# A change to a kernel

A Trainium2 kernel in raw Bass. Each change is traced through the code before it is run; then its result is given, and at the end why.

## The inputs

From the reference program:

~~~python
D_MODEL = 1024
BATCH = 1
SEQ = 512
DEPTH = 1
CHUNK = 64
N_META = 16
Q_BLOCK = 128
HEAD_DIM = 64
ROPE_DIM = HEAD_DIM // 4
ROPE_THETA = 500000.0
SB_HEADS = 8
DSA_HEADS = 8
KV_LATENT = 128
NOPE_DIM = HEAD_DIM - ROPE_DIM
IDX_HEADS = 8
IDX_DIM = 64
TOPK_MAX = 256
N_GROUPS = 4
EXP_PER_GROUP = 8
N_EXPERTS = N_GROUPS * EXP_PER_GROUP
TOP_E = 2
D_EXPERT = 512
EXPERT_BLOCK = 128
NORM_EPS = 1e-6
SB_W = SB_HEADS * HEAD_DIM
DSA_W = DSA_HEADS * HEAD_DIM
SPLITS = (SB_W, SB_W, SB_W, DSA_W, KV_LATENT, ROPE_DIM, IDX_HEADS * IDX_DIM, IDX_DIM, IDX_HEADS, D_MODEL, D_MODEL)
IN_WIDTH = 3 * SB_W + DSA_W + KV_LATENT + ROPE_DIM + IDX_HEADS * IDX_DIM + IDX_DIM + IDX_HEADS + 2 * D_MODEL
D_MIX = D_MODEL
CONV_CH = D_MIX // 2
CONV_GROUPS = 8
CONV_K = 3
N_HEADS = 8
N_KV_HEADS = 2
ATTN_WIDTH = N_HEADS * HEAD_DIM
KV_WIDTH = N_KV_HEADS * HEAD_DIM
IN_WIDTH_2 = 3 * CONV_CH + ATTN_WIDTH + 2 * KV_WIDTH
WINDOW = 128
BLOCK = 128
N_BUCKETS = 32
MAX_DISTANCE = 128
def setup_inputs(seed=0):
    out = dict(first_inputs(seed))
    for name, value in second_inputs(seed + 1).items():
        if name != "x":
            out[name + "_2"] = value
    return out
def setup_inputs(seed=0):
    import zlib
    import numpy as np
    out = dict(_drawn_inputs(seed))
    spreads = {}
    factors = {'b_group': 2.943,
     'b_router': 2.982,
     'q_norm_g_2': 4.786,
     'k_norm_g_2': 4.656,
     'sinks_2': 200.0}
    for name, (base, spread) in spreads.items():
        noise = np.random.default_rng([zlib.crc32(name.encode()), seed]).standard_normal(out[name].shape)
        drawn = base * np.exp(spread * noise) if base else spread * noise
        out[name] = jnp.asarray(drawn.astype(out[name].dtype))
    for name, factor in factors.items():
        out[name] = (out[name] * factor).astype(out[name].dtype)
    return out
~~~

## The kernel

This version passes the check below. Parts that the changes do not touch are left out, as marked.

~~~python
import numpy as np
import concourse.bass as bass
from concourse import mybir
from concourse.alu_op_type import AluOpType as ALU
from contextlib import ExitStack
from functools import partial
F32 = mybir.dt.float32
F32R = mybir.dt.float32r
U32 = mybir.dt.uint32
I32 = mybir.dt.int32
F16 = mybir.dt.float16
ACT = mybir.ActivationFunctionType
# ... lines 13 to 20 left out
        self.sem, self.by, self.n, self.at, self.total = sem, by, 0, {}, None
# ... lines 22 to 40 left out
    def then_inc(self, sem, value):
        return self
# ... lines 43 to 47 left out
    def wait_ge(self, sem, value):
        if value > self.seen.get(id(sem), 0):
            self.seen[id(sem)] = value
            if not self.counting:
                self.eng.wait_ge(sem, value)
# ... lines 53 to 88 left out
ARENA = 53200
RING = 4096
O_TEMP = 16384
# ... lines 92 to 103 left out
class Stage:
    def __init__(self, counter, name, engines):
        has = engines.split()
        self.pe = counter(name + "_pe") if "pe" in has else None
        self.ac = counter(name + "_act") if "ac" in has else None
        self.dv = counter(name + "_dve") if "dv" in has else None
        self.po = counter(name + "_pool") if "po" in has else None
# ... lines 111 to 120 left out
def build(nc, A, ctx):
    with nc.sbuf_tensor("arena", [128, ARENA], F32) as AR:
# ... lines 123 to 131 left out
    def alias(off, words):
        if (off, words) not in names:
            with ExitStack() as before:
                if off:
                    before.enter_context(nc.sbuf_tensor(f"before_{off}_{words}", [128, off], F32))
                with nc.sbuf_tensor(f"rounded_{off}_{words}", [128, words], F32R) as r:
# ... lines 138 to 141 left out
    def at(off, n):
        return AR[:, off:off + n]
    def at3(off, a, b):
        return AR[:, off:off + a * b].rearrange("p (a b) -> p a b", a=a)
    def short(off, n):
        return AR[:, off:off + n // 2].bitcast(F16)
# ... lines 148 to 171 left out
    o = O_TEMP
# ... lines 173 to 194 left out
    SQ = at3(O_TEMP + 8 * TK, 8, TK)
# ... lines 196 to 210 left out
    d_index_rows, d_query_rows = dma_counter("index_rows"), dma_counter("query_rows")
# ... lines 212 to 214 left out
        sp.dma_start(out=at(off, src.shape[1] if len(src.shape) == 2 else 4096), in_=src).then_inc(*ring[slot](*name))
    FULL, XONLY = halves(TK), [(0, T)]
    def inputs_sp(sp):
        sp.dma_start(out=MT, in_=A["metaT"]).then_inc(*d_gain())
        sp.dma_start(out=VEC, in_=A["vec"]).then_inc(*d_gain())
# ... lines 220 to 222 left out
        sp.dma_start(out=at(0, 1024), in_=A["wp1"][0][:, 0:1024]).then_inc(*d_block())
        sp.dma_start(out=CST[:, 0:C_ONE], in_=A["cst"][:, 0:C_ONE]).then_inc(*d_in())
        sp.dma_start(out=CST[:, C_NEG:C_N], in_=A["cst"][:, C_NEG:C_N]).then_inc(*d_in())
        sp.dma_start(out=at(1024, 3072), in_=A["wp1"][0][:, 1024:4096]).then_inc(*ring[0]("wp1", 0))
        fetch(sp, 1, RING, A["wp1"][1], "wp1", 1)
        sp.dma_start(out=COS, in_=A["cos"]).then_inc(*d_tab())
        sp.dma_start(out=SIN, in_=A["sin"]).then_inc(*d_tab())
        sp.dma_start(out=WUK, in_=A["wukT"]).then_inc(*d_tab())
        sp.dma_start(out=WUV, in_=A["wuv"]).then_inc(*d_tab())
# ... lines 232 to 258 left out
    def norm1_dv(dv):
# ... lines 260 to 265 left out
        for k in range(8):
            dv.wait_ge(*N1.ac["upper", k])
            dv.scalar_tensor_tensor(u_part(k, 1), XT[:, k, :], gain(k), u_part(k, 0).bitcast(F32), ALU.mult, ALU.subtract).then_inc(
                *N1.dv("lower", k))
# ... lines 270 to 307 left out
    def proj_sp(sp):
        sp.wait_ge(*P.dv["split", 3])
        fetch(sp, 0, 0, A["wp1"][2], "wp1", 2)
        sp.wait_ge(*P.dv["split", 7])
        fetch(sp, 1, RING, A["wp1"][3], "wp1", 3)
        sp.wait_ge(*P.dv["split", 11])
# ... lines 314 to 317 left out
        sp.wait_ge(*P.dv["split", 15])
# ... lines 319 to 322 left out
        sp.wait_ge(*P.dv["split", 17])
# ... lines 324 to 330 left out
        sp.dma_start(out=KID[64:128, :], in_=KIX[0:64, :]).then_inc(*d_rot())
# ... lines 332 to 340 left out
    def split_upper(ac, i):
        raw, there = proj_raw(i)
        ac.wait_ge(*there)
        if i >= 3:
            ac.wait_ge(*P.pe["chunk", i - 3])
        ac.activation(parts(WSP1[i % 3], 8)[:, 0], raw, ACT.Copy).then_inc(*P.ac("split", i))
    def split_lower(dv, i):
        raw, there = proj_raw(i)
        v = parts(WSP1[i % 3], 8)
        dv.wait_ge(*there)
        dv.wait_ge(*P.ac["split", i])
        dv.tensor_tensor(v[:, 1], raw, v[:, 0].bitcast(F32), ALU.subtract).then_inc(*P.dv("split", i))
    def proj_pe(pe):
# ... lines 354 to 358 left out
        def project(j, b, hs, base):
            pe.wait_ge(*P.dv["split", j])
            claim(*range(b, b + len(hs)))
            w = parts(WSP1[j % 3], 8)
            for i, (a, n) in enumerate(hs):
                for k in range(8):
                    pe.wait_ge(*N1.dv["lower", k])
# ... lines 366 to 496 left out
            dv.tensor_tensor(t2, PS[:, b, :], si, ALU.mult).then_inc(*P.dv(name, "read"))
# ... lines 498 to 594 left out
    U_LO = [alias(O_TEMP + 2 * TK * y, 2 * TK)[:, :].rearrange("p (k t) -> p k t", k=2)[:, :, META:TK] for y in range(4)]
# ... lines 596 to 611 left out
    def gate_lower(po, i):
        for half in range(2):
            po.wait_ge(*D.ac["upper", i, half])
            po.tensor_tensor(gate_lo(i, half), gate_raw(i, half), GATE_HI[i % 3][half].bitcast(F32), ALU.subtract).then_inc(
                *D.po("lower", i, half))
# ... lines 617 to 693 left out
        ac.activation(e, e, ACT.Exp, scale=-1.0).then_inc(*S.ac())
        ac.wait_ge(*S.ac.now())
        ac.activation(e, e, ACT.Ln, bias=1.0).then_inc(*S.ac(*name))
# ... lines 697 to 742 left out
    def stick_dv(dv):
        for h in range(8):
# ... lines 745 to 752 left out
            if h in (1, 2, 3, 4):
                y = h - 1
                dv.wait_ge(*S.ac["u", y])
                dv.tensor_tensor(U_LO[y], UT[:, 2 * y:2 * y + 2, META:TK],
                                 U_HI[y].bitcast(F32), ALU.subtract).then_inc(*S.dv("u", y))
# ... lines 758 to 766 left out
        po.affine_select(out=x, in_=x, pattern=[[1, 128]], compare_op=ALU.is_gt, fill=0.0,
                         base=0, channel_multiplier=-1).then_inc(*S.po(*name))
# ... lines 769 to 781 left out
    OLAT = at3(O_TEMP + 8 * TK, 8, T)
    YB = QI
    o_va = O_TEMP + 8 * TK + 4 * TK + 4 * T
# ... lines 785 to 805 left out
        sp.dma_start(out=XT[:, :, META:TK], in_=A["xT"].rearrange("(k p) t -> p k t", p=128)).then_inc(*d_x2())
        wait_all(sp, D)
    def sparse_pe(pe):
# ... lines 809 to 814 left out
        def gate():
# ... lines 816 to 818 left out
            for k in range(8):
                pe.wait_ge(*D.po["lower", i, k // 4])
# ... lines 821 to 826 left out
        def index(n):
            nk, np_, w = keys_of(n)
            for j in range(4):
                for i in range(np_):
                    for x in range(2):
                        p0, b = 64 * x, 2 * x + i
                        claim(b)
                        ins = pe.matmul(PS[:, b, 0:w], QI[p0:p0 + 64, j, 128 * n:128 * n + 128],
                                        (KID if x else KIX)[p0:p0 + 64, i * w:i * w + w], True, True)
                        if i == np_ - 1:
                            ins.then_inc(*D.pe("index", n, 2 * j + x))
                        bank[b] = D.ac["index", n, 2 * j + x]
# ... lines 839 to 869 left out
        index(0)
        gate()
        gate()
        for n in range(4):
            if n < 3:
                index(n + 1)
# ... lines 876 to 889 left out
    def sparse_ac(ac):
# ... lines 891 to 898 left out
        def index(n):
            nk, np_, w = keys_of(n)
            for h in range(8):
                b = 2 * (h % 2)
                if n or h > 1:
                    ac.wait_ge(*(D.dv["score", n, h - 2] if h > 1 else D.dv["score", n - 1, h + 6]))
                ac.wait_ge(*D.pe["index", n, h])
                ac.activation(RS[h % 2][:, 0:nk].rearrange("p (a b) -> p a b", a=np_), PS[:, b:b + np_, 0:w], ACT.Relu).then_inc(
                    *D.ac("index", n, h))
        gate_upper(ac, 1)
        index(0)
# ... lines 910 to 912 left out
        before = None
        for n in range(4):
            nk, _, _ = keys_of(n)
            if n < 3:
                index(n + 1)
# ... lines 918 to 945 left out
    def sparse_dv(dv):
# ... lines 947 to 949 left out
        def scores(n):
            sc = SCM[n % 2]
            for h in range(8):
                dv.wait_ge(*D.ac["index", n, h])
# ... lines 954 to 981 left out
        before = None
# ... lines 983 to 1016 left out
    def sparse_po(po):
        made = [1]
        def lower(count):
# ... lines 1020 to 1023 left out
        lower(16)
        wait_all(po, D)
    U = Stage(counter, "up", "pe ac dv")
    o = O_TEMP + 8 * TK
    ZT = [at3(o + 1024 * i, 2, T) for i in range(2)]; o += 2048
    YR = [[alias(x + 2048 * i, 2048) for i in range(2)] for x in (O_TEMP, o)]; o += 4096
# ... lines 1030 to 1032 left out
    assert o_qi + 4 * T + 4096 <= O_TEMP + 21904
# ... lines 1034 to 1045 left out
    def rows_lower(dv, x, i):
        v = parts(YR[x][i], 2)
        dv.wait_ge(*U.ac["y", x, i])
        dv.tensor_tensor(v[:, 1], Y2[x][:, 2 * i:2 * i + 2, :], v[:, 0].bitcast(F32), ALU.subtract).then_inc(*U.dv("y", x, i))
    def split_up(ac, i):
        raw, there, kk = up_raw(i)
        ac.wait_ge(*there)
# ... lines 1053 to 1055 left out
    def split_rest(dv, i):
        raw, there, kk = up_raw(i)
        v = parts(WSPU[i % 4], kk)
        dv.wait_ge(*there)
        dv.wait_ge(*U.ac["w", i])
        dv.tensor_tensor(v[:, 1], raw, v[:, 0].bitcast(F32), ALU.subtract).then_inc(*U.dv("w", i))
# ... lines 1062 to 1064 left out
        sp.dma_start(out=WGR[:, :, 0:36], in_=A["wgr"].rearrange("p (k e) -> p k e", k=8)).then_inc(*d_rt())
        sp.dma_start(out=BGR, in_=A["bgr"]).then_inc(*d_rt())
        sp.dma_start(out=SNK, in_=A["snk"]).then_inc(*d_rt())
        sp.dma_start(out=RB8[0:32, :], in_=A["relb"]).then_inc(*d_rt())
        sp.dma_start(out=HOT[0:32, :], in_=A["hot"]).then_inc(*d_rt())
        sp.dma_start(out=GFF, in_=A["gffn"]).then_inc(*d_rt())
# ... lines 1071 to 1144 left out
    def up_dv(dv):
# ... lines 1146 to 1152 left out
        for m in range(4):
# ... lines 1154 to 1167 left out
            dv.tensor_tensor(v[:, 1], ZT[m % 2], v[:, 0].bitcast(F32), ALU.subtract).then_inc(*U.dv("zr", m))
# ... lines 1169 to 1181 left out
    o = O_TEMP + 2 * RING
# ... lines 1183 to 1238 left out
    PLACES = [(5, O_TEMP + RING), (4, O_TEMP), (1, RING), (7, o_free), (0, 0), (2, 2 * RING), (3, 3 * RING), (6, o_w2x), (8, o_utok)]
# ... lines 1240 to 1245 left out
        sp.dma_start(out=at(off, 4096), in_=A[MATS[i % 3]][i // 3].rearrange(ROWS_IN[i % 3], p=128)).then_inc(
            *ring[s]("expert", i))
# ... lines 1248 to 1268 left out
    def route_pe(pe):
# ... lines 1270 to 1296 left out
        ins.then_inc(*R.pe("index"))
# ... lines 1298 to 1325 left out
    def route_dv(dv):
# ... lines 1327 to 1388 left out
        dv.tensor_tensor(XD, XP, XD, ALU.subtract).then_inc(*R.dv())
# ... lines 1390 to 1405 left out
        dv.tensor_tensor(RBASE, rows, RTM, ALU.subtract).then_inc(*R.dv())
# ... lines 1407 to 1414 left out
        dv.wait_ge(*R.pe["index"])
# ... lines 1416 to 1422 left out
        for i in range(2):
            dv.tensor_copy(XI[64 * i:64 * i + 64, :].bitcast(U32), FILL[64 * i:64 * i + 64, i:32:2]).then_inc(
                *(R.dv("index") if i else R.dv()))
# ... lines 1426 to 1428 left out
        dv.tensor_copy(YI.bitcast(U32), FILL[:, NS:2 * NS]).then_inc(*R.dv("y index"))
# ... lines 1430 to 1433 left out
        dv.tensor_tensor(GF, EV[:, :, 1], EV[:, :, 0], ALU.subtract).then_inc(*R.dv("gap"))
# ... lines 1435 to 1453 left out
        po.indirect_dma_start(out=XR[g % 2], out_offset=None, in_=xu,
                              in_offset=bass.IndirectOffsetOnAxis(ap=XI[:, g:g + 1].bitcast(U32), axis=0),
                              bounds_check=T - 1, oob_is_err=False).then_inc(*d_x[g % 2]("x", g))
    def store_y(po, s, x, inc):
        po.indirect_dma_start(out=yb, out_offset=bass.IndirectOffsetOnAxis(ap=YI[:, s:s + 1].bitcast(U32), axis=0),
                              in_=YS[x], in_offset=None, bounds_check=4 * T + 127, oob_is_err=False).then_inc(*inc)
    def route_po(po):
# ... lines 1461 to 1466 left out
        po.wait_ge(*R.dv["index"])
# ... lines 1468 to 1748 left out
        sp.dma_start(out=rs, in_=RSC).then_inc(*d_bias("rs"))
# ... lines 1750 to 1759 left out
    o = O_TEMP
# ... lines 1761 to 1770 left out
    assert o >= O_TEMP + 16384
    BI = at3(o, 8, 256); o += 2048
    RSC = AR[0:8, o:o + 384]; o += 384
# ... lines 1774 to 1842 left out
    def final_dv(dv, ahead):
        def own():
            dv.wait_ge(*FN.dv.now())
        def rest(k):
            v = parts(HNR[k // 2], 2)
            dv.wait_ge(*F.ac["hn", k])
            dv.scalar_tensor_tensor(v[:, 1, k % 2, :], HNF[:, k, :], MOD[:, k:k + 1], v[:, 0, k % 2, :].bitcast(F32),
                                    ALU.add, ALU.subtract).then_inc(*F.dv("hn", k))
# ... lines 1851 to 1891 left out
    def splits_ac(ac):
        made = [0]
        def ahead(j):
            while made[0] < min(j, 26):
                i = made[0]
                made[0] += 1
                raw, there = mix_raw(i)
                ac.wait_ge(*there)
# ... lines 1900 to 1903 left out
    def splits_dv(dv):
        made = [0]
        def ahead(j):
            while made[0] < min(j, 26):
                i = made[0]
                made[0] += 1
                raw, there = mix_raw(i)
                v = parts(WSPF[i % 4], 8)
                dv.wait_ge(*there)
                dv.wait_ge(*F.ac["w", i])
                dv.tensor_tensor(v[:, 1], raw, v[:, 0].bitcast(F32), ALU.subtract).then_inc(*F.dv("w", i))
# ... lines 1915 to 1920 left out
    def mix_pe(pe):
        final_pe(pe)
        before = [None] * 8
# ... lines 1924 to 1926 left out
        def product(j, b, ks, rows, there):
            w = parts(WSPF[j % 4], 8)
            for k in ks:
                pe.wait_ge(*there(k))
# ... lines 1931 to 2041 left out
        def there(k):
            return F.dv["conv split", k // 2] if k < 4 else F.dv["y split", 3]
        def begin(i):
# ... lines 2045 to 2047 left out
            product(18 + i, b, (0, 1), rows, there)
        before[4:6] = [F.dv["uc", 3], F.dv["yc", 3]]
        before[3] = F.dv["score", 3]
# ... lines 2051 to 2058 left out
        before[0], before[1], before[2], before[6] = F.dv["mean", 3], F.dv["normed", 3], F.dv["normed", 3], F.ac["y square", 3]
        for i in range(8):
# ... lines 2061 to 2066 left out
            for k in ks:
                pe.wait_ge(*there(k))
# ... lines 2069 to 2077 left out
    def mix_ac(ac):
# ... lines 2079 to 2123 left out
        def normed(r):
            ac.wait_ge(*F.dv["normed", r])
            for y in range(2):
                ac.activation(parts(YZ[y], 2)[:, 0, :, 128 * r:128 * r + 128], YT2[:, 2 * y:2 * y + 2, 128 * r:128 * r + 128],
                              ACT.Copy).then_inc(*F.ac("y split", r, y))
        def conv_split(i):
# ... lines 2130 to 2134 left out
            ac.activation(parts(HCR[i], 2)[:, 0], YC[:, 2 * i:2 * i + 2, :], ACT.Copy).then_inc(*F.ac("conv split", i))
# ... lines 2136 to 2172 left out
    def mix_dv(dv):
# ... lines 2174 to 2239 left out
        def split(r):
            for y in range(2):
                v = parts(YZ[y], 2)[:, :, :, 128 * r:128 * r + 128]
                dv.wait_ge(*F.ac["y split", r, y])
                dv.tensor_tensor(v[:, 1], YT2[:, 2 * y:2 * y + 2, 128 * r:128 * r + 128], v[:, 0].bitcast(F32),
                                 ALU.subtract).then_inc(*(F.dv("y split", r) if y else F.dv()))
        def conv_split(i):
            v = parts(HCR[i], 2)
            dv.wait_ge(*F.ac["conv split", i])
            dv.tensor_tensor(v[:, 1], YC[:, 2 * i:2 * i + 2, :], v[:, 0].bitcast(F32), ALU.subtract).then_inc(
                *F.dv("conv split", i))
        dv.wait_ge(*d_bias.end())
        for i in range(12):
# ... lines 2253 to 2278 left out
            if i in SCALES:
                split(SCALES[i])
# ... lines 2281 to 2288 left out
        split(2)
        means(3)
        normed(3)
        split(3)
# ... lines 2293 to 2304 left out
    KEYS = at3(O_TEMP + 1536, 16, 128)
    xs = nc.dram_tensor("xs", [128, 8, 512], F32, kind="Internal").ap()
    hs = nc.dram_tensor("hs", [128, 8, 512], F32, kind="Internal").ap()
    DT, SMALL_T = 320, 64
    gd = nc.dram_tensor("gd", [128, 32, DT, 4], F32, kind="Internal").ap()
    o = O_TEMP + 1536
# ... lines 2311 to 2315 left out
    assert o <= 2 * O_TEMP
    o = 2 * O_TEMP
# ... lines 2318 to 2363 left out
    PARTS16 = short(OW + 4640, 2 * DT).rearrange("p (s t) -> p s t", s=2)
# ... lines 2365 to 2368 left out
    FH = [alias(O_TEMP + 9216 + 1024 * k, 1024) for k in range(5)] + [alias(O_EQ + 1024 * k, 1024) for k in range(3)]
    WQH = [alias(O_TEMP, 1024), alias(O_EQ + 3072, 1024)]
    o = O_TEMP + 9216 + 5 * 1024
    FU = [o, 0, 2048, 2 * RING, 2 * RING + 2048, RING, RING + 2048, 0]
    assert o + 2048 <= 2 * O_TEMP
    FUH = [alias(x, 1024) for x in FU]
    FUL = [alias(x + 1024, 1024) for x in FU]
    FP = [at(3 * RING + DT * i, DT) for i in range(8)]
# ... lines 2377 to 2379 left out
    def query_rows(k):
        return FH[k][:, :].rearrange("p (s t) -> p s t", s=2)
# ... lines 2382 to 2399 left out
        sp.dma_start(out=KEYS, in_=A["keysT"]).then_inc(*d_keys())
# ... lines 2401 to 2403 left out
        sp.dma_start(out=xs, in_=X).then_inc(*d_xs("xs"))
        sp.dma_start(out=hs, in_=H2).then_inc(*d_xs("hs"))
# ... lines 2406 to 2413 left out
    def keys_pe(pe):
# ... lines 2415 to 2427 left out
        for c in range(16):
# ... lines 2429 to 2433 left out
            for k in range(8):
                pe.wait_ge(*Y.ac["rows", k])
                pe.matmul(PS[:, f, :], w[0][:, k, :], query_rows(k)[:, 0, :], k == 0, False)
            pe.wait_ge(*Y.po["wq", c])
            for k in range(8):
                pe.matmul(PS[:, f, :], w[1][:, k, :], query_rows(k)[:, 0, :], False, False)
            for k in range(8):
                pe.wait_ge(*K.dv["rows", k])
                ins = pe.matmul(PS[:, f, :], w[0][:, k, :], query_rows(k)[:, 1, :], False, k == 7)
# ... lines 2443 to 2446 left out
        for u in range(8):
            pe.wait_ge(*Y.po["lower", u])
# ... lines 2449 to 2453 left out
            for k in range(8):
                hv = query_rows(k)[:, :, 0:DT]
                for i, (x, y) in enumerate(THREE):
                    ins = pe.matmul(PS[:, u % 3, 0:DT], w[x][:, k, :], hv[:, y, :], k == 0 and i == 0, k == 7 and i == 2)
# ... lines 2458 to 2460 left out
    def out_first(ac, u):
        ac.wait_ge(*Y.pe["product", u])
        ac.activation(FP[u], PS[:, u % 3, 0:DT], ACT.Gelu_apprx_tanh).then_inc(*Y.ac("out", u))
    def keys_ac(ac):
# ... lines 2465 to 2480 left out
        for k in range(8):
            ac.wait_ge(*N3.dv["out", k])
            ac.activation(query_rows(k)[:, 0], H2[:, k, :], ACT.Identity, bias=MOD[:, 24 + k:25 + k]).then_inc(*Y.ac("rows", k))
# ... lines 2484 to 2526 left out
    def keys_dv(dv):
# ... lines 2528 to 2559 left out
        for k in range(8):
            dv.wait_ge(*Y.ac["rows", k])
            dv.scalar_tensor_tensor(query_rows(k)[:, 1], H2[:, k, :], MOD[:, 24 + k:25 + k], query_rows(k)[:, 0].bitcast(F32),
                                    ALU.add, ALU.subtract).then_inc(*K.dv("rows", k))
# ... lines 2564 to 2575 left out
        dv.tensor_copy(SF, SI.bitcast(U32)).then_inc(*K.dv("index"))
        wait_all(dv, K)
    def keys_po(po):
        def query_rest(c):
            po.wait_ge(*Y.ac["wq", c])
            po.tensor_tensor(query_lower(c)[:, :], query_raw(c), WQH[c % 2][:, :].bitcast(F32), ALU.subtract).then_inc(
                *Y.po("wq", c))
        def first_rest(u):
            po.wait_ge(*Y.ac["upper", u])
            po.tensor_tensor(FUL[u][:, :], at(FU[u] + 1024, 1024), FUH[u][:, :].bitcast(F32), ALU.subtract).then_inc(
                *Y.po("lower", u))
# ... lines 2587 to 2597 left out
                first_rest(FIRST_SPLIT[c])
        sums(6)
        first_rest(5)
        first_rest(6)
        first_rest(7)
        wait_all(po, K)
        po.wait_ge(*d_xs["hs"])
    G = Stage(counter, "gather", "pe ac dv po")
    d_gd = [[dma_counter(f"gd{i}{j}") for j in range(4)] for i in range(2)]
    d_small = dma_counter("small")
    SPL = [alias(x, 2048) for x in (8192, 6144, 4096, 2048, 0)]
    FB = 3 * RING
    GG_W = 2 * DT + SMALL_T
    assert FB + 8 * DT <= FB + 3072 == 15360
    rows = [O_TEMP + 2048 + 1024 * i for i in range(6)] + [15360] + [O_TEMP, O_TEMP + 1024] + [FB + 1024 * i for i in range(3)]
    o = O_TEMP + 128 * SMALL_T
    assert rows[5] + 1024 == o
    H2R = at3(o, 8, DT)
    GSL = [o + 4 * DT * i for i in range(2)]; o += 8 * DT
    RAW = [o, o + 2048, 10240]; o += 4096
    G_FIRST = [o, o + 768]
    slots = [o]; o += GG_W
    W32 = [at3(o + 64 * i, 2, 32) for i in range(4)]; o += 256
    assert max(o, G_FIRST[1] + 768) <= 2 * O_TEMP
    o = 2 * O_TEMP
    HSR = [alias(o + 4 * DT * i, 4 * DT) for i in range(4)]; o += 16 * DT
    slots += [o, o + GG_W]; o += 2 * GG_W
    ZS, WT, BOTH = at(o, 128), at(o + 128, 64), at(o + 192, 64); o += 256
    Z2 = at(o, SMALL_T); o += SMALL_T
    slots += [o]; o += GG_W
    assert o <= O_IT
    GGR = [alias(x, GG_W) for x in slots]
    o = OW
    GE = [at(o + DT * i, DT) for i in range(3)]; o += 3 * DT
    H2T = at(o, 1024); o += 1024
    H2T2 = at(o, 1024); o += 1024
    QUARTER_OF = [0, 0, 1, 1, 2, 2, 3, 3, 0, 0, 0, 0, 0, 0]
    ROWS_OF = [at(x, 1024) for x in [o, o + 1024] + rows]
    H2S = at3(FB + 8 * DT, 8, 512 - DT)
    assert FB + 8 * DT + 8 * (512 - DT) == O_TEMP
    assert o + 2048 <= 52624
    LEAD = 2
    QUADS_OF = (32, 32, 16)
# ... lines 2641 to 2647 stand in the diff
        n = max(n for n in CHOICE if CHOICE[n] <= q4)
        return n, q4 - CHOICE[n]
    def tile_of(q4):
        return min(q4 // 32, 2)
    def g_of(x):
        o = 0 if x % 2 else O_TEMP
        return AR[:, o:o + 8192].rearrange("p (a t r) -> p a t r", a=32, r=4)
    def hs_parts(y):
        return HSR[y][:, :].rearrange("p (s k t) -> p s k t", s=2, k=2)
    OCTS = QUADS // 2
# ... lines 2658 to 2664 stand in the diff
    def of_oct(o8):
        m = tile_of(2 * o8)
        t0 = 8 * o8 - 128 * m
        return m, turned16(m)[:, :, t0:t0 + 8].rearrange("p s (g t) -> p s g t", g=4)
    PARTS = ((0, 0), (0, 4), (1, 0), (1, 4))
    IPARTS = ((0, 0), (0, 8), (1, 0), (1, 8))
    def own_of(n, s, i):
        return SF[:, n].rearrange("p (h s) i -> p s i h", s=2)[:, s, i:i + 8].unsqueeze(3).to_broadcast([128, 8, 8, 16])
    def own_indices(s, h):
        v = SF3.rearrange("p (h s) k -> p h s k", s=2)
        return v[:, h:h + 4, s, :].unsqueeze(2).to_broadcast([128, 4, 16, 16])
    def gather_pe(pe):
        def codes(n, part):
            s, i0 = IPARTS[part]
            pe.wait_ge(*G.ac["identity"])
            if n and part == 0:
                pe.wait_ge(*G.dv["eq", n, 1, 8])
            pe.wait_ge(*(G.po if n else G.dv)["own", n, s, i0])
            for i in range(i0, i0 + 8):
                ins = pe.matmul(codes_of(n)[:, 128 * s:128 * s + 128], ID16, EQ[n > 0][s][:, i, :], i == 0, i == 15)
            if part == 3:
                ins.then_inc(*G.pe("codes", n))
        def turn(n):
            pe.wait_ge(*G.ac["codes", n])
            pe.wait_ge(*G.dv["split"])
            if n == 2:
                pe.wait_ge(*G.dv["number", n])
            if n:
                pe.wait_ge(*G.dv["it", n - 1])
            for s in range(4):
                ins = pe.transpose(turned16(n)[:, s, :], (IAB16 + [x[:, 128 * n:128 * n + 128] for x in WHL])[s], ID16)
            if n == 2:
                ins = pe.transpose(PS[:, 7, 384:512], NUMF, IDENT)
            ins.then_inc(*G.pe("turn", n))
        for part in range(4):
            codes(0, part)
        turn(0)
        pe.wait_ge(*Y.ac["out", 7])
        for m in range(3):
            for x4 in range(QUADS_OF[m]):
                q4 = FIRST[m] + x4
                o8, b = q4 // 2, q4 % 6
                i = o8 % NB
                pe.wait_ge(*G.dv["hot", o8])
                pe.wait_ge(*G.po["hot", o8])
                pe.wait_ge(*G.ac["hot", o8])
                if q4 > 5:
                    pe.wait_ge(*G.ac["g", q4 - 6 + 1 - q4 % 2])
                for x in range(4):
                    t = 4 * (q4 % 2) + x
                    for part in (UPW, LOW):
                        ins = pe.matmul(PS[:, b, 128 * x:128 * x + 128], EQS[i][:, 1, t // 2, :, t % 2], part[i][:, t // 2, :, t % 2], part is UPW, part is LOW)
                ins.then_inc(*G.pe("g", q4))
                n, step = chosen_in(q4)
                if step in SUM:
                    codes(n, SUM.index(step))
                if step == TURN:
                    turn(n)
    def gather_ac(ac):
        def own():
            for s, i in IPARTS:
                ac.activation(OWN[s][:, i:i + 8].rearrange("p i (h k) -> p i h k", h=8), own_of(0, s, i), ACT.Copy).then_inc(
                    *G.ac("own", 0, s, i))
        def codes(n):
            ac.wait_ge(*G.pe["codes", n])
            ac.activation(short(OW + 5024, 256), codes_of(n), ACT.Copy).then_inc(*G.ac("codes", n))
        def exps(n):
            if n == 0:
                ac.wait_ge(*G.dv["px"])
                ac.activation(PX, PX, ACT.Exp).then_inc(*G.ac("px"))
            elif n == 2:
                ac.wait_ge(*G.dv["pxs"])
                ac.activation(PXS, PXS, ACT.Exp).then_inc(*G.ac("pxs"))
        def weighted(o8):
            i = o8 % NB
            ac.wait_ge(*G.dv["first8", o8])
            low = low_by_scalar(o8)
            for x in range(2):
                ac.activation(UPW[i][:, 3, :, x], EQS[i][:, 0, 3, :, x], ACT.Copy, scale=WSC[:, 0, o8, x:x + 1]).then_inc(
                    *(G.ac("hot", o8) if x and not low else G.ac()))
            for x in range(low):
                ac.activation(LOW[i][:, 3, :, x], EQS[i][:, 0, 3, :, x], ACT.Copy, scale=WSC[:, 1, o8, x:x + 1]).then_inc(
# ... lines 2747 to 2752 stand in the diff
        for m in range(3):
            for x4 in range(QUADS_OF[m]):
                q4 = FIRST[m] + x4
                if q4 % 2 == 0 and q4 // 2 + LEAD < OCTS:
                    weighted(q4 // 2 + LEAD)
                x, y4 = q4 // 16, q4 % 16
                if x > 1 and y4 == 0:
                    for q in range(4):
                        ac.wait_ge(*d_gd[x % 2][q]["g", x - 2])
                if q4 % 2:
                    b = q4 % 6 - 1
                    both = PS[:, b:b + 2, :].rearrange("p b c -> p (b c)")
                    ac.wait_ge(*G.pe["g", q4])
                    ac.activation(g_of(x)[:, :, 4 * y4 - 4:4 * y4 + 4, :], both.rearrange("p (x a r) -> p a x r", x=8, r=4),
                                  ACT.Copy, scale=1.0 / ONE16).then_inc(*G.ac("g", q4))
                if q4 == EARLY_SPLIT:
                    split_act(ac, 0)
                n, step = chosen_in(q4)
                if step == EXPS:
                    exps(n)
# ... lines 2773 to 2782 stand in the diff
        def own():
            dv.wait_ge(*G.dv.now())
        def pairs(n, *those):
            for s, i in those:
                eq, mine = EQ[n > 0][s][:, i:i + 8, :], OWN[s][:, i:i + 8, :]
                own()
                dv.wait_ge(*G.ac["identity"])
                if n:
                    dv.tensor_tensor(eq, PH[s][:, 128 * n:128 * n + 128].unsqueeze(1).to_broadcast([128, 8, 128]), io[:, i:i + 8].unsqueeze(2).to_broadcast([128, 8, 128]),
                                     ALU.is_equal).then_inc(*G.dv("eq", n, s, i))
                else:
                    dv.tensor_tensor(eq.rearrange("p i (b a) -> p i b a", a=8),
                                     PH[s][:, 0:128].rearrange("p (b a) -> p b a", a=8).unsqueeze(1).to_broadcast([128, 8, 16, 8]),
                                     IOR[:, i:i + 8].unsqueeze(2).to_broadcast([128, 8, 16, 8]), ALU.is_equal).then_inc(*G.dv())
                    dv.wait_ge(*G.ac["own", n, s, i])
                    own()
                    dv.tensor_tensor(eq, eq, mine, ALU.mult).then_inc(*G.dv("own", n, s, i))
        def places():
            best = TV[:, 0:3].rearrange("p n h k -> p (n h) k")
            ti = TI[:, 0:3].rearrange("p n h k -> p (n h k)").bitcast(U32)
            first, second = PH
            own()
            dv.tensor_tensor(PX, best, best[:, :, 0:1].to_broadcast([128, 24, 16]), ALU.subtract).then_inc(*G.dv("px"))
            dv.tensor_scalar(EIGHTHS, ti, 3, None, ALU.logical_shift_right).then_inc(*G.dv())
            dv.tensor_scalar(QUARTERS, ti, 2, None, ALU.logical_shift_right).then_inc(*G.dv())
            dv.tensor_copy(RANK, ti).then_inc(*G.dv())
            own()
            dv.tensor_copy(first, EIGHTHS).then_inc(*G.dv())
            dv.tensor_copy(second, QUARTERS).then_inc(*G.dv())
            own()
            dv.tensor_scalar(first, first, -1.0, 0.0, ALU.add, ALU.max).then_inc(*G.dv())
            own()
            dv.scalar_tensor_tensor(first, second, -6.0, first, ALU.add, ALU.max).then_inc(*G.dv())
            own()
            dv.scalar_tensor_tensor(first, RANK, -48.0, first, ALU.add, ALU.max).then_inc(*G.dv())
            own()
            dv.tensor_scalar(second, first, 8.0, 8.0, ALU.mult, ALU.add).then_inc(*G.dv())
            dv.tensor_scalar(CAP_AT, first, 4.0, 24.0, ALU.mult, ALU.add).then_inc(*G.dv())
            own()
            dv.scalar_tensor_tensor(second, first, 16.0, second, ALU.mult, ALU.min).then_inc(*G.dv())
            dv.scalar_tensor_tensor(CAP_AT, first, 48.0, CAP_AT, ALU.add, ALU.min).then_inc(*G.dv())
            own()
            dv.tensor_tensor(second, second, CAP_AT, ALU.min).then_inc(*G.dv())
            own()
            dv.tensor_tensor(second, RANK, second, ALU.subtract).then_inc(*G.dv())
        def weights():
# ... lines 2829 to 2839 left out
            dv.scalar_tensor_tensor(WHL[1], flat, ONE16, WHL[0], ALU.mult, ALU.subtract).then_inc(*G.dv("split"))
# ... lines 2841 to 2850 left out
        def last_tile():
            own()
            dv.tensor_tensor(PXS.rearrange("p (h k) -> p h k", h=8), TV[:, 3], TV[:, 3, :, 0:1].to_broadcast([128, 8, 16]),
                             ALU.subtract).then_inc(*G.dv("pxs"))
            dv.tensor_copy(SF3, SF[:, 3]).then_inc(*G.dv())
        def number():
            dv.wait_ge(*G.ac["codes", 2])
            dv.scalar_tensor_tensor(NUMF, IAB16[0], 128.0, IAB16[1], ALU.mult, ALU.add).then_inc(*G.dv("number", 2))
            own()
            dv.tensor_copy(NUM2.bitcast(U32), NUMF).then_inc(*G.dv("idx", 2))
        def equal(o8):
            i, (m, there) = o8 % NB, of_oct(o8)
            dv.wait_ge(*G.dv["it", m])
            if o8 >= NB:
                dv.wait_ge(*G.pe["g", 2 * (o8 - NB) + 1])
            for s in range(2):
                dv.tensor_tensor(EQS[i][:, s], IO2.rearrange("p (a t) -> p a t", t=2).unsqueeze(1).to_broadcast([128, 4, 128, 2]),
                                 there[:, s].unsqueeze(2).to_broadcast([128, 4, 128, 2]), ALU.is_equal).then_inc(
                    *(G.dv("eq8", o8) if s else G.dv("first8", o8)))
        def weighted(o8):
            i, (m, there) = o8 % NB, of_oct(o8)
            dv.wait_ge(*G.dv["first8", o8])
            dv.tensor_tensor(UPW[i][:, 0:3], EQS[i][:, 0, 0:3], there[:, 2, 0:3].unsqueeze(2).to_broadcast([128, 3, 128, 2]),
                             ALU.mult).then_inc(*G.dv("hot", o8))
        dv.wait_ge(*K.ac["s", 14])
        dv.tensor_copy(io, IO[:, 0:16]).then_inc(*G.dv())
        dv.wait_ge(*G.ac["identity"])
        places()
        pairs(0, *IPARTS)
        weights()
        turned_in(0)
        equal(0)
        equal(1)
        weighted(0)
        for m in range(3):
            for x4 in range(QUADS_OF[m]):
                q4 = FIRST[m] + x4
                o8 = q4 // 2 + LEAD
                if q4 % 2 == 0 and o8 < OCTS:
                    equal(o8)
                if q4 % 2 == 0 and o8 <= OCTS:
                    weighted(o8 - 1)
                n, step = chosen_in(q4)
                if (n, step) == (2, 0):
                    last_tile()
                if step in PICK:
                    pairs(n, IPARTS[PICK.index(step)])
                if (n, step) == (2, NUMBER):
# ... lines 2899 to 2913 stand in the diff
            eq = EQ[1][s][:, i:i + 8].rearrange("p i (h k) -> p i h k", h=8)
            po.tensor_tensor(eq, eq, own_of(n, s, i), ALU.mult).then_inc(*G.po("own", n, s, i))
        def weighted(o8):
            i, w = o8 % NB, 4 - low_by_scalar(o8) // 2
            po.wait_ge(*G.dv["first8", o8])
            po.tensor_tensor(LOW[i][:, 0:w], EQS[i][:, 0, 0:w],
                             PARTS16[:, 1, 8 * o8:8 * o8 + 2 * w].rearrange("p (g t) -> p g t", t=2).unsqueeze(2).to_broadcast([128, w, 128, 2]),
                             ALU.mult).then_inc(*G.po("hot", o8))
        for o8 in range(LEAD):
            weighted(o8)
        for m in range(3):
            for x4 in range(QUADS_OF[m]):
                q4 = FIRST[m] + x4
                if q4 % 2 == 0 and q4 // 2 + LEAD < OCTS:
                    weighted(q4 // 2 + LEAD)
# ... lines 2929 to 2934 stand in the diff
    AHEAD = 3
    UNITS = dense_units()
    LOOP, TAIL = UNITS[:-3], (125, 126, 127)
    assert tuple(UNITS[-3:]) == tuple(("v", x) for x in TAIL)
    FEW, REST, ROUNDS = SMALL_T, 128, 32
    DOTS, FEW_DOTS, SUMS = {}, {}, {}
    for k in range(FEW):
        FEW_DOTS.setdefault(3 + 52 * k // FEW, []).append(k)
    for k in range(REST):
        DOTS.setdefault(57 + 88 * k // REST, []).append(k)
        SUMS.setdefault(148 + 92 * k // REST, []).append(k)
    WEIGHTS = {56: "few", 146: "rest"}
    ROUND = {63 + 175 * r // 31: r for r in range(ROUNDS)}
    FOLD = {240: "few", 244: "rest"}
    ROWS_IN_TURN = []
    for j in range(len(UNITS)):
        ROWS_IN_TURN += [("few dot", k, 0) for k in FEW_DOTS.get(j, [])]
        ROWS_IN_TURN += [("dot", k, 0) for k in DOTS.get(j, [])]
        ROWS_IN_TURN += [("sum", k, 0) for k in SUMS.get(j, [])]
        if j in ROUND:
            ROWS_IN_TURN += [("round", ROUND[j], c) for c in range(2)]
    ROW_NO = {x: i for i, x in enumerate(ROWS_IN_TURN)}
    def unit(kind, x):
        return UNITS.index((kind, x))
    def rows_of(*x):
        i = ROW_NO[x]
        return ROWS_OF[i % len(ROWS_OF)], d_rows[i % len(ROWS_OF)]["row", i]
    def raw_piece(sp, c):
        sp.dma_start(out=at(RAW[c % 3], 2048), in_=A["uv"][c]).then_inc(*ring[c % 3]("raw", c))
    def g_piece(sp, p):
        sp.dma_start(out=at(GSL[p % 2], 4 * DT), in_=gd[:, p].rearrange("p t r -> p (t r)")).then_inc(*ring[3 + p % 2]("g", p))
    def g_slice(x):
        return at(GSL[(x // 4) % 2], 4 * DT).rearrange("p (t r) -> p t r", r=4)[:, :, x % 4]
    TURNED_ROWS = [at(O_TEMP + 2048 + 1024 * i, 1024) for i in range(3)]
    def dense_sp(sp):
        def write(x, q):
# ... lines 2971 to 2976 stand in the diff
        sp.dma_start(out=H2S, in_=hs[:, :, DT:512]).then_inc(*d_hrest("rest"))
        for x in range(3):
            sp.wait_ge(*G.ac["g", 16 * x + 15])
            for q in range(4):
                write(x, q)
        sp.wait_ge(*G.dv["px2"])
        sp.wait_ge(*G.dv["idx", 2])
        for c in range(2):
            sp.dma_start(out=PXS2[64 * c:64 * c + 64, :], in_=PX2[64:128, 64 * c:64 * c + 64]).then_inc(*d_small())
            sp.dma_start(out=IDX2[64 * c:64 * c + 64, :], in_=NUM2[64:128, 64 * c:64 * c + 64]).then_inc(*d_small())
        sp.wait_ge(*d_gd[1][0]["g", 1])
        sp.wait_ge(*d_gd[0][0]["g", 2])
        for p in range(2):
            sp.dma_start(out=at3(G_FIRST[p], 192, 4), in_=gd[:, p, 0:192, :]).then_inc(*ring[3 + p]("g", p))
        sp.wait_ge(*G.ac["g", 63])
        for q in (3, 2, 1, 0):
            write(3, q)
        wait_all(sp, G)
        write(4, 0)
        def piece(c):
            sp.wait_ge(*E.dv["split", 2 * (c - 3) + 1])
            if c >= 8 and c % 4 == 0 and c < 124 - 3:
                p = c // 4 + 1
                kind, x = UNITS[2 * c - 4]
                assert (kind, x) == ("u", 4 * p)
                if p > 3:
                    sp.wait_ge(*E.dv["weighted", 4 * p - 5])
                sp.wait_ge(*d_gd[0][p // 8]["g", 4])
                g_piece(sp, p)
            raw_piece(sp, c)
        sp.wait_ge(*d_gd[1][0]["g", 3])
        sp.wait_ge(*d_gd[0][0]["g", 4])
        g_piece(sp, 2)
        piece(3)
        write(4, 1)
        piece(4)
        write(4, 2)
        piece(5)
        write(4, 3)
        for c in range(6, len(UNITS) // 2):
            if c == 40:
                sp.wait_ge(*E.dv["idx", 3])
                sp.dma_start(out=X, in_=xs).then_inc(*d_xl("x"))
# ... lines 3020 to 3023 left out
        sp.dma_start(out=out[:, :, DT:T], in_=X[:, :, DT:T]).then_inc(*d_out())
        for n in (0, 2, 1):
            t0, t1 = 128 * n, min(128 * n + 128, DT)
# ... lines 3027 to 3030 left out
    def gated(x):
        return at(FB + DT * x, DT) if x < 8 else GE[x % 3]
    def gg_of(x):
        return GGR[x % 4][:, 0:2 * DT].rearrange("p (s t) -> p s t", s=2)
# ... lines 3035 to 3063 left out
    def dense_pe(pe):
# ... lines 3065 to 3082 left out
                if name == "few":
                    for p in (0, 64):
                        ins = pe.matmul(PS[p:p + 64, 6 + k // 4, c:c + 128], H2S[:, k, 0:FEW], IDENT, True, True)
                else:
                    ins = pe.transpose(PS[:, 6 + k // 4, c:c + 128], H2S[:, k, FEW:FEW + 128], IDENT)
            ins.then_inc(*E.pe("few rows" if name == "few" else "rows"))
        def few_weights():
            pe.wait_ge(*E.dv["w", "few"])
            for c in range(2):
                p = 64 * c
                ins = pe.matmul(PS[p:p + 64, 6, 0:64], Z2[p:p + 64, :], IDENT[p:p + 64, p:p + 64], True, True)
            ins.then_inc(*E.pe("wt"))
        def fold_few():
            pe.wait_ge(*E.ac["few sum"])
            for k in range(4):
                ins = pe.transpose(PS[:, 6, 128 * k:128 * k + 128], H2T2[:, 128 * k:128 * k + 128], IDENT)
            ins.then_inc(*E.pe("fold", "few"))
        def fold_rest():
            pe.wait_ge(*E.dv["sum", REST - 1])
            pe.wait_ge(*E.dv["fold", "few", 7])
            pe.wait_ge(*E.ac["gelu", 127])
            for k in range(8):
                ins = pe.transpose(PS[:, 6 + k // 4, 128 * (k % 4):128 * (k % 4) + 128], H2T[:, 128 * k:128 * k + 128], IDENT)
            ins.then_inc(*E.pe("fold", "rest"))
        def sums_of(j, x, n):
            gg, v = gg_of(x), SPL[j % 5][:, :].rearrange("p (s d) -> p s d", s=2)
            if n < 2:
                for i, (y, z) in enumerate(THREE):
                    for half in range(2):
                        ins = pe.matmul(PS[:, 2 * n + half, :], gg[:, z, 128 * n:128 * n + 128], v[:, y, 512 * half:512 * half + 512],
                                        x == 0 and i == 0, x == 127 and i == 2)
                return ins
            for half in range(2):
                ins = pe.matmul(PS[:, 4 + half, :], GGR[x % 4][:, 576:704], v[:, 0, 512 * half:512 * half + 512], x == 0, False)
            for half in range(2):
                ins = pe.matmul(PS[0:64, 4 + half, :], gg[:, 0, 256:DT], v[:, 1, 512 * half:512 * half + 512], False, x == 127)
            return ins
        def turn(n):
            pe.wait_ge(*E.ac["turned", n])
            pe.wait_ge(*E.dv["turned", n])
            for k in range(8):
                rows = TURNED_ROWS[n][:, 128 * k:128 * k + 128]
                if n < 2:
                    ins = pe.transpose(PS[:, 2 * n + k // 4, 128 * (k % 4):128 * (k % 4) + 128], rows, IDENT)
# ... lines 3127 to 3134 stand in the diff
            if j == 1:
                pe.wait_ge(*G.ac["g", QUADS - 1])
            if j == 2:
                rows_of_hidden("few")
            elif j == 4:
                rows_of_hidden("rest")
            if x > 8 and kind == "u":
                pe.wait_ge(*(E.ac["gelu", x - 1] if x > 9 else E.ac["rows"]))
            if kind == "u":
                w = SPL[j % 5][:, :].rearrange("p (s k b) -> p s k b", s=2, k=8)
                for k in range(8):
                    hv = hs_parts(k // 2)[:, :, k % 2, :]
                    for i, (y, z) in enumerate(THREE):
                        ins = pe.matmul(PS[:, 7, 0:DT], w[:, y, k, :], hv[:, z, :], k == 0 and i == 0, k == 7 and i == 2)
            else:
                pe.wait_ge(*E.dv["gg", x])
                sums_of(j, x, 1)
                ins = sums_of(j, x, 2)
                ins = sums_of(j, x, 0)
            ins.then_inc(*E.pe("done", j))
            if WEIGHTS.get(j - 2) == "few":
                few_weights()
            if j in ROUND:
                gather_round(ROUND[j])
            if j in FOLD:
                (fold_rest if FOLD[j] == "rest" else fold_few)()
        for n in (0, 2, 1):
            for x in TAIL:
                pe.wait_ge(*E.dv["split", unit("v", x)])
                pe.wait_ge(*E.dv["gg", x])
                ins = sums_of(unit("v", x), x, n)
            ins.then_inc(*E.pe("tile", n))
            if n == 2:
                turn(0)
        turn(2)
        turn(1)
    def split_act(ac, j):
        if j >= 5:
            ac.wait_ge(*E.pe["done", j - 5])
        elif j:
            ac.wait_ge(*d_gd[1][4 - j]["g", 3])
        if j == 4:
            ac.wait_ge(*E.dv["weighted", 7])
        ac.wait_ge(*ring[(j // 2) % 3]["raw", j // 2])
        ac.activation(SPL[j % 5][:, 0:1024], at(RAW[(j // 2) % 3] + 1024 * (j % 2), 1024), ACT.Copy).then_inc(*E.ac("split", j))
    def dense_ac(ac):
        def split(j):
            split_act(ac, j)
        def upper(x, e):
# ... lines 3184 to 3187 left out
            ac.activation(GGR[x % 4][:, 2 * DT:GG_W], e[:, 256:DT], ACT.Copy).then_inc(*E.ac("gg", x))
        split(1)
        split(2)
        for x in range(4):
            upper(x, gated(x))
        for j, (kind, x) in enumerate(UNITS):
            if j + AHEAD < len(UNITS):
                split(j + AHEAD)
# ... lines 3196 to 3201 left out
            if kind == "u":
# ... lines 3203 to 3206 left out
                ac.activation(e, PS[:, 7, 0:DT], ACT.Gelu_apprx_tanh).then_inc(*E.ac("gelu", x))
# ... lines 3208 to 3221 left out
    def dense_dv(dv):
        def split(j):
            s = SPL[j % 5]
            dv.wait_ge(*E.ac["split", j])
            if j == 4:
                dv.wait_ge(*E.dv["weighted", 7])
            dv.tensor_tensor(s[:, 1024:2048], at(RAW[(j // 2) % 3] + 1024 * (j % 2), 1024), s[:, 0:1024].bitcast(F32),
                             ALU.subtract).then_inc(*E.dv("split", j))
# ... lines 3230 to 3234 left out
        def product(x):
            e, p = at(FB + DT * x, DT), x // 4
# ... lines 3237 to 3241 left out
        def product_end(x):
            e, p = at(FB + DT * x, DT), x // 4
            dv.tensor_tensor(e[:, 256:DT], e[:, 256:DT], g_of(4)[:, p, :, x % 4], ALU.mult).then_inc(*E.dv("weighted", x))
        def lower(x, e):
            gg = gg_of(x)
            dv.wait_ge(*E.ac["gg", x])
            dv.tensor_tensor(gg[:, 1, :], e, gg[:, 0, :].bitcast(F32), ALU.subtract).then_inc(*E.dv("gg", x))
        def choice():
# ... lines 3250 to 3281 left out
            dv.tensor_tensor(PI[1], PI[2], PI[1], ALU.subtract).then_inc(*E.dv())
# ... lines 3283 to 3311 left out
        split(1)
        lower(0, gated(0))
        product_end(2)
        product_end(3)
        lower(1, gated(1))
        split(2)
        for x in range(4, 8):
            if x < 6:
                lower(x - 2, gated(x - 2))
# ... lines 3321 to 3323 left out
        for j, (kind, x) in enumerate(UNITS):
            if j + AHEAD < len(UNITS):
                split(j + AHEAD)
# ... lines 3327 to 3330 left out
            elif kind == "v" and x < 124:
                if x == 4:
                    weigh(8)
                lower(x + 4, gated(x + 4))
            for k in FEW_DOTS.get(j, []):
                row, there = rows_of("few dot", k, 0)
                dv.wait_ge(*E.ac["few rows"])
                dv.wait_ge(*there)
                dv.tensor_tensor_reduce(row, row, H2T2, 1.0, 0.0, ALU.mult, ALU.add, Z2[:, k:k + 1]).then_inc(*E.dv("few dot", k))
            for k in DOTS.get(j, []):
                row, there = rows_of("dot", k, 0)
                dv.wait_ge(*E.ac["rows"])
                dv.wait_ge(*there)
                dv.tensor_tensor_reduce(row, row, H2T, 1.0, 0.0, ALU.mult, ALU.add, ZS[:, k:k + 1]).then_inc(*E.dv("dot", k))
            for k in SUMS.get(j, []):
                row, there = rows_of("sum", k, 0)
                dv.wait_ge(*there)
# ... lines 3348 to 3372 left out
            if j in FOLD:
# ... lines 3374 to 3376 left out
                for k in range(8):
                    c = 128 * (k % 4)
                    src = PS[:, 6, c + 64 * (k // 4):c + 64 * (k // 4) + 64] if few else PS[:, 6 + k // 4, c:c + 128]
                    dst = X[:, k, DT:DT + FEW] if few else X[:, k, DT + FEW:T]
# ... lines 3381 to 3385 left out
        def folded(n):
            dv.wait_ge(*E.pe["turned", n])
            for k in range(8):
                if n == 2:
                    src, dst = PS[:, 4, 64 * k:64 * k + 64], X[:, k, 256:DT]
# ... lines 3391 to 3528 left out
~~~

## The check

Each version is built for the chip and then run in the instruction-level simulator with its race detector on. The run must end, and the outputs must be finite and agree with the reference within bounds. A version can fail by a data race, a semaphore race, a deadlock, NaN or inf, wrong values, a read of memory that it has not written, or a refusal by the build. The simulator fills memory that was never written with NaN and refuses most reads of bytes that still belong to an earlier tile.

## Change 1, to the kernel above

~~~diff
--- before.py
+++ after.py
@@ -2641,7 +2641,7 @@
     FIRST = (0, 32, 64, 80)
     QUADS = 80
     CHOICE = {1: 0, 2: 32}
-    EARLY_SPLIT, H_AT = 14, (22, 26, 50, 55)
+    EARLY_SPLIT, H_AT = 14, {50: 2, 55: 3}
     EXPS, PICK, SUM, CODES, TURN = 0, (9, 10, 11, 12), (13, 14, 15, 16), 17, 20
     NUMBER, THERE = 19, 22
     def chosen_in(q4):
@@ -2658,7 +2658,7 @@
     def codes_of(n):
         return PS[:, 6, 128:384] if n == 1 else PS[:, 7, 0:256]
     def low_by_scalar(o8):
-        return 2 if o8 % 2 else 0
+        return 2 if o8 % 4 else 0
     def turned16(n):
         there = PS[:, 6, 256:512] if n == 1 else PS[:, 7, 0:256]
         return there.bitcast(F16).rearrange("p (s t) -> p s t", s=4)
@@ -2747,6 +2747,10 @@
                     *(G.ac("hot", o8) if x else G.ac()))
         own()
         exps(0)
+        for y in range(2):
+            for s in range(2):
+                there = AR[:, O_TEMP + 9216 + 2048 * y:O_TEMP + 9216 + 2048 * y + 2048].rearrange("p (k s t) -> p k s t", k=2, s=2)
+                ac.activation(hs_parts(y)[:, s], there[:, :, s, 0:DT], ACT.Copy).then_inc(*(G.ac("h", y) if s else G.ac()))
         codes(0)
         for o8 in range(LEAD):
             weighted(o8)
@@ -2773,10 +2777,9 @@
                 if step == CODES:
                     codes(n)
                 if q4 in H_AT:
-                    y = H_AT.index(q4)
+                    y = H_AT[q4]
                     ac.wait_ge(*d_hl["h"])
-                    if y > 1:
-                        ac.wait_ge(*G.pe["codes", 2])
+                    ac.wait_ge(*G.pe["codes", 2])
                     ac.activation(hs_parts(y)[:, 0], H2R[:, 2 * y:2 * y + 2, :], ACT.Copy).then_inc(*G.ac("h", y))
     def gather_dv(dv):
         io = PS[:, 6, 0:16]
@@ -2899,15 +2902,6 @@
                     number()
                 if step == THERE:
                     turned_in(n)
-                if q4 - 4 in H_AT:
-                    y = H_AT.index(q4 - 4)
-                    hv = hs_parts(y)
-                    dv.wait_ge(*G.ac["h", y])
-                    dv.tensor_tensor(hv[:, 1], H2R[:, 2 * y:2 * y + 2, :], hv[:, 0].bitcast(F32), ALU.subtract).then_inc(*G.dv("h", y))
-                if q4 == EARLY_SPLIT + 4:
-                    dv.wait_ge(*E.ac["split", 0])
-                    dv.tensor_tensor(SPL[0][:, 1024:2048], at(RAW[0], 1024), SPL[0][:, 0:1024].bitcast(F32), ALU.subtract).then_inc(
-                        *G.dv("lower"))
     def gather_po(po):
         def pick(n, s, i):
             po.wait_ge(*G.dv["eq", n, s, i])
@@ -2929,6 +2923,15 @@
                 n, step = chosen_in(q4)
                 if step in PICK:
                     pick(n, *IPARTS[PICK.index(step)])
+                if q4 - 1 in H_AT:
+                    y = H_AT[q4 - 1]
+                    hv = hs_parts(y)
+                    po.wait_ge(*G.ac["h", y])
+                    po.tensor_tensor(hv[:, 1], H2R[:, 2 * y:2 * y + 2, :], hv[:, 0].bitcast(F32), ALU.subtract).then_inc(*G.po("h", y))
+                if q4 == EARLY_SPLIT + 2:
+                    po.wait_ge(*E.ac["split", 0])
+                    po.tensor_tensor(SPL[0][:, 1024:2048], at(RAW[0], 1024), SPL[0][:, 0:1024].bitcast(F32), ALU.subtract).then_inc(
+                        *G.po("split"))
     E = Stage(counter, "dense", "pe ac dv")
     d_out = dma_counter("out")
     d_rows = [dma_counter(f"rows{i}") for i in range(len(ROWS_OF))]
@@ -2971,6 +2974,7 @@
             a0 = 2 if x > 2 and q == 0 else 8 * q
             sp.dma_start(out=gd[:, a0:8 * q + 8, 64 * x:64 * x + 64, :], in_=g_of(x)[:, a0:8 * q + 8]).then_inc(*d_gd[x % 2][q]("g", x))
         sp.wait_ge(*Y.pe["product", 7])
+        sp.wait_ge(*G.ac["h", 1])
         sp.dma_start(out=H2R, in_=hs[:, :, 0:DT]).then_inc(*d_hl("h"))
         for c in range(3):
             raw_piece(sp, c)
@@ -3127,8 +3131,8 @@
                 else:
                     ins = pe.matmul(PS[:, 4, 64 * k:64 * k + 64], rows, BOTH, True, True)
             ins.then_inc(*E.pe("turned", n))
-        pe.wait_ge(*G.dv["h", 3])
-        pe.wait_ge(*G.dv["lower"])
+        pe.wait_ge(*G.po["h", 3])
+        pe.wait_ge(*G.po["split"])
         for j, (kind, x) in enumerate(LOOP):
             if j:
                 pe.wait_ge(*E.dv["split", j])
~~~

### Trace

1. The diff, in order.
   - `H_AT` becomes `{50: 2, 55: 3}`, so the steps for y = 0 and 1 at q4 = 22 and 26 go.
   - `low_by_scalar` gives 2 for o8 % 4 in 1, 2, 3. This touches `LOW[i][:, 3]`, `WSC[:, 1]` and the Pool width `w`.
   - `gather_ac` gains four copies after `exps(0)`, from `AR` at O_TEMP + 9216 into `HSR[0]` and `HSR[1]`, named `("h", 0)` and `("h", 1)`.
   - The ACT step in the loop now always waits for `G.pe["codes", 2]`.
   - The DVE loop loses the lower halves and the early lower split.
   - The Pool loop gains the lower halves for y = 2, 3 at q4 = 51, 56, and the split of `SPL[0]` at q4 = 16.
   - SP waits for `G.ac["h", 1]` before loading `H2R`.
   - PE waits for `G.po["h", 3]` and `G.po["split"]`.

2. Do the new copies read the right bytes? `FH[k]` starts at 16384 + 9216 + 1024k for k < 5, and `query_rows(k)` views it as (s=2, t=512). For y = 0 the view starts at 25600 and covers FH[0] and FH[1]; for y = 1 it starts at 27648 and covers FH[2] and FH[3]. `(k s t)` with k=2, s=2 gives t = 512, so `there[:, :, s, 0:DT]` is [128, 2, 320] with row step 1024. `hs_parts(y)[:, s]` is also [128, 2, 320]. Shapes and indices agree.

3. Is the value the same as before? The old path rounded `H2R`, loaded from `hs`. `query_rows(k)[:, 0]` is `H2 + MOD[24+k]` rounded, and `[:, 1]` is the remainder. Whether `H2` had the bias when stored lies in omitted code. The first eight dense products already use `hv = query_rows(k)[:, :, 0:DT]`, and their results `FP[0..7]` sit at `FB + DT*x`, where `gated(x)` for x < 8 reads them. Both are therefore the same hidden rows for one dense layer. The upper copy is already rounded, so copying keeps it, and the lower was already F32R. This closes.

4. Who wrote those bytes before ACT reads them? ACT wrote the upper halves and DVE the lower ones, with `K.dv("rows", k)`. ACT reaches the copies through `exps(0)`, which waits for `G.dv["px"]`. `keys_dv` ends with `wait_all(dv, K)`, and px is issued after it. The px increment therefore carries the completed DVE rows. ACT's own upper writes are behind `K.dv["rows", k]`, since DVE waited for `Y.ac["rows", k]`. This closes.

5. Who overwrites the source? `H2R` is 24576..27136 and overlaps FH[0] and FH[1]. `RAW[0]` is 27136..29184 and `RAW[1]` is 29184..31232, overlapping FH[1] to FH[4]. All are loaded on SP after `sp.wait_ge(*G.ac["h", 1])`. The name h 1 is attached to the fourth copy (y = 1, s = 1). On the strict FIFO ACT queue its count also covers the three counted copies before it. `g_of(0)` ends at 24576 and stays below the source. The old wait for product 7 remains, for PE readers of FH[4] and the rest. This closes.

6. Does that wait form a cycle? SP needs h 1, h 1 needs px, and px needs DVE's start of `places()`, which waits for identity and `K.ac["s", 14]`. The printed gather code asks nothing of this SP load before it. The raw pieces follow, and ACT needs raw 0 only at q4 = 14. `codes(0)` is merely four copies later. No cycle appears.

7. Destination: `HSR[0]` is 32768..34048 and `HSR[1]` is 34048..35328. They were first written at q4 = 22 and 26, and are now written while DVE may be in `places()` or `pairs(0)`. What else lives there? `TV[:, 3]` and `SF[:, 3]` are read at q4 = 32 by `last_tile`, after the old writes, so they are elsewhere. `PH`, `WHL` and `EQ[1]` are used after q4 = 26 for n = 2, so they are elsewhere too. Tensors that die before 22 are not excluded by that argument: `EQ[0]`, `RANK`, `EIGHTHS`, `QUARTERS`, `CAP_AT` and `OWN`. Their offsets stand in omitted lines. If `EQ[0]` lay there, the ACT copies would race with DVE's `is_equal` writes. No printed line shows such an overlap, so this remains a risk and not a finding. The same holds for any keys-stage buffer a DMA still reads; the `hs` store's wait is printed only on Pool.

8. `H_AT` at 50: ACT waits for `d_hl["h"]` and `codes 2`. PE finishes part 3 for n = 2 at q4 = 48 after g 48. By then ACT has issued `weighted(26)` and beyond, and PE needs only hot 24, so there is no cycle. Pool at 51 waits for h 2 and at 56 for h 3, with `weighted(30)` issued before the latter. The Pool subtraction has SBUF operands only: `H2R`, `hv[:, 0]`, and output `hv[:, 1]`. The form with an F32R output is that of `query_rest`. The `H2R` load reaches Pool through ACT's `d_hl` wait, and `EQ[1]` readers through `codes 2`.

9. Early split: ACT issues split 0 at q4 = 14, needing g 13 at most. Pool at q4 = 16 first issues `weighted(10)`, then waits for `E.ac["split", 0]`. `equal(10)` waits for an earlier product whose Pool share was already issued in order. PE's g 14 and g 15 need hot 7, issued by ACT and Pool at q4 = 10 and by DVE at q4 = 12. Nothing waits backwards. `RAW[0]` is read there and refilled by `piece(3)` only after `wait_all(sp, G)`, and stage G includes Pool.

10. Removed DVE names: the printed consumers were `G.dv["h", 3]` and `G.dv["lower"]`, both replaced. `G.po["h", 3]` follows `G.ac["h", 3]`, which on ACT's queue is later than h 0, 1, 2; Pool's split at 16 and h 2 are named or earlier increments. PE therefore sees all four `HSR` tiles and `SPL[0]`.

11. Weighted share: for o8 = 2, ACT now writes `LOW[i][:, 3, :, 0]` and x = 1, and Pool takes w = 3 groups. For o8 = 4, Pool takes w = 4 and ACT none. The columns are disjoint and complete: 3 + 1 or 4. `G.ac("hot", o8)` lands on the last scalar write when low is 2. Slot reuse is held by `first8`, behind `G.pe["g", ...]`. The scale `WSC[:, 1, o8, x]` is now read for o8 = 2, 6, ...; its writer is in omitted lines. `WSC[:, 0, o8]` is needed for every o8, which fits one full write but does not prove it.

12. Weighing: every printed dependency closes. The riskiest new access whose closing line is visible is the `H2R` and raw load over the source rows, closed by `sp.wait_ge(*G.ac["h", 1])`. What remains open is the tenancy of 32768..35328 at the start of the gather, where a fault would be a data race, and then the even `WSC` entries. The forecast is a pass with a moderate reserve for that race.

Verdict before the run: it passes the check (chance of passing: 66 in 100).

### Result

The version read memory that it had not written, or went out of bounds.

~~~text
RuntimeError: Attempt to read data for sbuf tensor arena (id: 6) accessed memory that's potentially conflicting with
  - rounded_25600_1024 (line 137, 
~~~

## Trying a fix

The message, cut after "(line 137, ", reports a read through `arena` of bytes conflicting with `rounded_25600_1024`. By `alias`, that name means offset 25600, 1024 words. `FH[0]` starts at 16384 + 9216 = 25600; ACT and DVE wrote its halves through `query_rows(0)`. The new `there = AR[:, O_TEMP + 9216 + 2048 * y:...]` names the same words through `AR`, and its y = 0 copies read them before SP may load `H2R`. So the addresses are right but the tensor is wrong: the bytes still belong to the alias. y = 1 makes the same slip over `FH[2]` and `FH[3]`. The repair here is to read each row tile through its own alias. No single alias covers two tiles, so the copies go by row, with both halves in one, keeping four copies and both names.

~~~diff
--- before.py
+++ after.py
@@ -2749,7 +2749,7 @@
         exps(0)
         for y in range(2):
-            for s in range(2):
-                there = AR[:, O_TEMP + 9216 + 2048 * y:O_TEMP + 9216 + 2048 * y + 2048].rearrange("p (k s t) -> p k s t", k=2, s=2)
-                ac.activation(hs_parts(y)[:, s], there[:, :, s, 0:DT], ACT.Copy).then_inc(*(G.ac("h", y) if s else G.ac()))
+            for k in range(2):
+                ac.activation(hs_parts(y)[:, :, k, :], query_rows(2 * y + k)[:, :, 0:DT].bitcast(F32), ACT.Copy).then_inc(
+                    *(G.ac("h", y) if k else G.ac()))
         codes(0)
         for o8 in range(LEAD):
~~~

Each copy now reads one `FH` tile through the alias that wrote it, as `[128, 2, 320]` into an equal shape. The `.bitcast(F32)` on a strided alias view has printed precedents. Four increments remain, and `("h", 1)` is still the last, so SP's wait still covers all reads. The main risk was hidden by the refusal: what held 32768..35328 before `HSR[0]` and `HSR[1]`, perhaps still being read by a store, is not printed. That keeps the odds moderate. Chance of passing: 69 in 100.

The patched version passed the check.

The run confirms that the reads through `query_rows` are accepted and that no race over `HSR[0]` and `HSR[1]` is reported; the patched version was not run on a chip. The same words go to the same places under the same waits, so the patch leaves the program's data flow as before. It keeps every part of the change. It cures no fault that a chip would meet and only quiets the check. No other printed place needs mending.

## Why change 1 failed

The deciding rule comes from the message and the stated check: the simulator refuses most reads under one tensor of bytes last written under another, these ACT copies among them, however well the read is ordered. Before the change, ACT read `H2R`, which SP had loaded from `hs`. Writer and reader then both named the arena, and the rounded rows were left to readers that used their aliases.

A chip would not be harmed by this read. By the code's offsets both names mean the same bytes, and `G.dv["px"]` already puts the copies after the writes. Only the checker objects.

The trace in hindsight. Steps 2 and 4 closed too early: what they state of offsets, shapes and order holds, but neither asked under which tensor the bytes were written. Step 2 computed that the view starts at 25600 and covers FH[0] and FH[1], then closed on shapes and addresses. Step 4 asked "Who wrote those bytes before ACT reads them?" and answered with engines and semaphores only, never with the tensor name.

It was assumed that `AR` may read whatever lies at the address. The printed `alias` enters `nc.sbuf_tensor(f"rounded_{off}_{words}", ...)`, a tensor distinct from `arena`. Printed reads of rounded halves as F32 go through the alias and a bitcast, as in `query_rows(k)[:, 0].bitcast(F32)` and `WQH[c % 2][:, :].bitcast(F32)`.

Step 12 carried the error on by calling the load held by `sp.wait_ge(*G.ac["h", 1])` the riskiest point. The race left open in step 7 and the `WSC` doubt in step 11 concern writes to `HSR[0]` and `HSR[1]` and reads of `WSC` that the patched version still makes, and its run reported neither. The recounted offsets and shapes hold.

To carry over. When a change reads an aliased region in place of a reload, check the tensor name of the last write as well as its address and order: here a read through `AR` of bytes written through `alias` is refused.
